# A change to a kernel

A Trainium2 kernel in raw Bass. Each change is traced through the code before it is run; then its result is given, and at the end why.

## The inputs

From the reference program:

~~~python
D_MODEL = 1024
BATCH = 1
SEQ = 256
DEPTH = 2
N_MIXERS = 2
RET_QK_DIM = 256
RET_HEADS = D_MODEL // RET_QK_DIM
RET_V_DIM = 2 * RET_QK_DIM
RET_QK = RET_HEADS * RET_QK_DIM
RET_V = RET_HEADS * RET_V_DIM
RET_CHUNK = 128
ROPE_BASE = 10000.0
DILATED_PAIRS = ((128, 1), (512, 4), (2048, 16))
ATT_GROUPS = 3
ATT_HEAD_DIM = 64
ATT_HEADS = D_MODEL // ATT_HEAD_DIM
ATT_GROUP_W = ATT_HEADS * ATT_HEAD_DIM
BAND_BLOCK = 128
NUM_BUCKETS = 32
MAX_DISTANCE = 2048
D_FF = ((8 * D_MODEL + 3 * 256 - 1) // (3 * 256)) * 256
DEEPNORM_ALPHA = (2 * DEPTH) ** 0.25
DEEPNORM_BETA = (8 * DEPTH) ** -0.25
LN_EPS = 1e-5
GN_EPS = 1e-5
GRID_W = 64
CTX_LEN = 256
N_EVEN = (DEPTH + 1) // 2
N_ODD = DEPTH // 2
C_HYENA = D_MODEL // 2
C_NA = D_MODEL - C_HYENA
NA_HEAD_DIM = 32
NA_HEADS = C_NA // NA_HEAD_DIM
NA_WIN_R = 8
NA_WIN_C = 16
NA_QB = 16
NA_BAND = NA_QB + NA_WIN_C
HYENA_ORDER = 2
HYENA_SHORT = 3
HYENA_EMB = 33
HYENA_BANDS = (HYENA_EMB - 1) // 2
HYENA_FILTER_HID = 64
def setup_inputs(seed=0):
    out = dict(first_inputs(seed))
    for name, value in second_inputs(seed + 1).items():
        if name != "x":
            out[name + "_2"] = value
    return out
def setup_inputs(seed=0):
    import zlib
    import numpy as np
    out = dict(_drawn_inputs(seed))
    spreads = {}
    factors = {'rel_bias': 2.976,
     'hy_f_b1_2': 2.698,
     'hy_f_b2_2': 2.713,
     'hy_f_freq_2': 8.0,
     'na_rpb_2': 2.863,
     'b_router_2': 2.837,
     'final_g_2': 8.535,
     'hy_short_b_2': 2.808}
    for name, (base, spread) in spreads.items():
        noise = np.random.default_rng([zlib.crc32(name.encode()), seed]).standard_normal(out[name].shape)
        drawn = base * np.exp(spread * noise) if base else spread * noise
        out[name] = __import__('jax').numpy.asarray(drawn.astype(out[name].dtype))
    for name, factor in factors.items():
        out[name] = (out[name] * factor).astype(out[name].dtype)
    return out
~~~

## The kernel

This version passes the check below. Parts that the changes do not touch are left out, as marked.

~~~python
from contextlib import ExitStack
import numpy as np
import concourse.bass as bass
from concourse import mybir
F32 = mybir.dt.float32
ALU = mybir.AluOpType
ACT = mybir.ActivationFunctionType
AX_X = mybir.AxisListType.X
P = 128
T = 256
TT = T // P
D = 1024
KD = D // P
# ... lines 14 to 18 left out
ITEMS = 12
SLOT = 2048
BANK = 512
NEG = -1.0e30
# ... lines 23 to 29 left out
WIN_R, WIN_C, GRID_W = 8, 16, 64
HID, EMB = 64, 33
FFN = 2816
EXPERTS, FEXP = 8, 3584
# ... lines 34 to 73 left out
class Signal:
    def __init__(self, sem, stages, credits=0):
        self.sem = sem
        self.base = {}
        total = credits
        for name, count in stages:
            self.base[name] = total
            total += count
    def after(self, stage, k=0):
        return self.base[stage] + k + 1
def att_blocks(h):
    if h >= 12:
        return ()
    first = 9 * (h // 4 + 1) + (0, 3, 5, 7)[h % 4]
    return tuple(range(first, first + (3, 2, 2, 2)[h % 4]))
def build(nc, a, out):
    ctx = ExitStack()
    with ctx:
        def sb(name, shape, dt=F32):
            return ctx.enter_context(nc.sbuf_tensor(name, shape, dt))
        def sem(name):
            return ctx.enter_context(nc.semaphore(name))
        FR = mybir.dt.float32r
        raw3 = sb("raw3", [P, RING, SLOT])
        w_hi = sb("w_hi", [P, SPLIT, HALF], FR)
        w_lo = sb("w_lo", [P, SPLIT, HALF], FR)
        x_hi = sb("x_hi", [P, KD, T], FR)
        x_lo = sb("x_lo", [P, KD, T], FR)
        h_hi = sb("h_hi", [P, KD, T], FR)
        h_lo = sb("h_lo", [P, KD, T], FR)
        x_tok = sb("x_tok", [P, TT, D])
        work = sb("work", [P, TT, D])
        hid = sb("hid", [P, 2304])
        hid_at = nc.sbuf_base - 4 * 2304
        silu_sb = hid[:, 0:1024].rearrange("p (t n) -> p t n", t=2)
        h_tok = hid[:, 1024:2048].rearrange("p (t n) -> p t n", t=2)
        ln_gb = sb("ln_gb", [P, 2, D])
        sq = sb("sq", [P, 5, P])
        cols = sb("cols", [P, N_COLS])
        silu_c = sb("silu_c", [P, KD, 2])
        mod = sb("mod", [P, 4, 24, 2])
        mod_a = sb("mod_a", [P, KD, 2])
# ... lines 116 to 131 stand in the diff
        def over_big(name, at, *shape):
            return nc.alloc_sbuf_tensor_at(name, [P, *shape], FR, offset=big_at + 4 * at)
        ps = ctx.enter_context(nc.psum_tensor("ps", [P, 8, BANK], F32))
        ident, rev, ones, tri, iota = (sq[:, i, :] for i in range(5))
        psf = ps[:, :, :].rearrange("p b n -> p (b n)")
        def carve(at, *shape):
            n = int(np.prod(shape))
# ... lines 139 to 160 left out
        a_q_hi = over_big("a_q_hi", 0, 2, 2 * AG, T)
        a_q_lo = over_big("a_q_lo", 3072, 2, 2 * AG, T)
        a_k_hi = over_big("a_k_hi", 6144, 2, 2 * AG, T)
        a_k_lo = over_big("a_k_lo", 9216, 2, 2 * AG, T)
        a_v = over_big("a_v", 12288, 2, 2, TT, AG * T)
        a_p = hid[:, 0:1152]
# ... lines 167 to 189 left out
        y_rn = hid[:, 0:D].rearrange("p (o c) -> p o c", o=2)
# ... lines 191 to 193 left out
        n_k_hi = over_big("n_k_hi", 10752, 4, 2 * T)
        n_k_lo = over_big("n_k_lo", 12800, 4, 2 * T)
        n_v = over_big("n_v", 14848, 2, 4, HC)
# ... lines 197 to 199 left out
        n_p = hid[:, 0:1024].rearrange("p (t n) -> p t n", t=2)
        n_mask = hid[:, 1024:1280]
        n_mask_fr = nc.alloc_sbuf_tensor_at("n_mask_fr", [P, T], FR, offset=hid_at + 4 * 1280)
        ident_fr = nc.alloc_sbuf_tensor_at("ident_fr", [P, P], FR, offset=hid_at + 4 * 1536)
        n_pt_hi, n_q_hi = (h_hi[:, 4 * i:4 * i + 4, :] for i in range(2))
        n_pt_lo, n_q_lo = (h_lo[:, 4 * i:4 * i + 4, :] for i in range(2))
# ... lines 206 to 209 left out
            return bass.AP(n_bias.tensor, n_bias.offset + start, [[BIG, P], [768 - start, 2], [1, T]])
        f_cs = carve(0, 4, BANK)
        f_a = carve(2048, TT, 4, BANK)
        f_x = carve(6144, KD, T)
        mod_tmp = hid[:, 0:2048].rearrange("p (k t) -> p k t", k=KD)
        m_g = carve(0, 2, KD, P)
        m_yc = carve(2048, D)
# ... lines 217 to 222 stand in the diff
        def raw(s):
            return raw3[:, s, :] if s < RING else m_raw[:, s - RING, :]
        gates_dram = nc.dram_tensor("gate_rows", [1, 4 * D], F32, kind="Internal").ap()
        rows_dram = nc.dram_tensor("bias_rows", [AG * AH, ROWS_W], F32, kind="Internal").ap()
        landed = [sem(f"landed{s}") for s in range(RING_E)]
        ada_in = [sem(f"ada_in{s}") for s in range(ADA_SLOTS)]
        ada_used = sem("ada_used")
# ... lines 230 to 272 left out
        table_ready, ranked = sem("table_ready"), sem("ranked")
        sel_ready = sem("sel_ready")
        gathered = sem("gathered")
        m_tok_turned = sem("m_tok_turned")
        m_tok_saved = sem("m_tok_saved")
        m_g_saved = sem("m_g_saved")
        m_x_high = sem("m_x_high")
        m_x_cut = sem("m_x_cut")
        sel_turned = sem("sel_turned")
        yc_ready = sem("yc_ready")
        scattered = sem("scattered")
# ... lines 284 to 296 left out
        head_saved = Signal(sem("head_saved"), [("att", 2 * AH), ("nat", NH // 2)])
        probs_hi = Signal(sem("probs_hi"), HEADS)
        qkv_hi = sem("qkv_hi")
        att_scaled = sem("att_scaled")
        masked = sem("masked")
        in_hi = sem("in_hi")
        nat_scaled = sem("nat_scaled")
# ... lines 304 to 309 stand in the diff
        route_var = sem("route_var")
        dve_step, act_step = sem("dve_step"), sem("act_step")
        def used(stage, n):
            return SPLIT + 2 * (FIRST_BLOCK[stage] + n) + 2
        block = ctx.enter_context(nc.Block())
        @block.sync
        def _(sp):
            def load(stage, n, src, at=HERE):
# ... lines 318 to 328 left out
                k = src.shape[1]
                sp.dma_start(raw(SLOT_OF[b]).rearrange("p (k w) -> p k w", k=k), src
# ... lines 331 to 337 left out
            def load_glu(stage, units, odd, gate, up, dn, at=HERE):
                def unit(j, n, at):
                    for m, half in ((gate, 0), (gate, 1), (up, 0), (up, 1)):
# ... lines 341 to 404 left out
            sp.wait_ge(table_ready, 1)
            count = sp.value_load(table[0:1, ITEMS - 1:ITEMS], min_val=EXPERTS, max_val=ITEMS - 1)
# ... lines 407 to 409 left out
            for b in range(AHEAD):
                sp.wait_ge(split_ready, count * 84 + (2 * (FIRST_BLOCK["moe"] + b - RING_E) + 2))
# ... lines 412 to 417 left out
        def _(pool):
# ... lines 419 to 425 left out
            pool.dma_start(router_b[:, :], a["b_router_2"].partition_broadcast(P)).then_inc(aux["router"], 16)
# ... lines 427 to 509 left out
        def _(pe):
            mm = nc.tensor.matmul
# ... lines 512 to 517 left out
            def mm3(dst, lhs, rhs, start, stop):
                mm(dst, lhs[0], rhs[0], start=start, stop=False)
                mm(dst, lhs[0], rhs[1], start=False, stop=False)
                return mm(dst, lhs[1], rhs[0], start=False, stop=stop)
            def x_tile(k, t):
                return x_hi[:, k, t * P:(t + 1) * P], x_lo[:, k, t * P:(t + 1) * P]
            def x_all(k):
                return x_hi[:, k, :], x_lo[:, k, :]
# ... lines 526 to 572 left out
            def glu(stage, units, odd, tiles, lhs, at=HERE, per_item=0, after_first=None, in_second=None,
# ... lines 574 to 600 left out
                def unit(u, n, at):
# ... lines 602 to 608 left out
                    if u == 0 and per_item:
                        pe.wait_ge(yc_ready, at.plus(1, 0, 1))
# ... lines 611 to 617 left out
                if per_item:
                    pe.wait_ge(m_g_saved, at.plus(4, 0, 2))
# ... lines 620 to 652 left out
            def modulation(hl, stage):
                bank = 4 + hl % 2
# ... lines 655 to 680 left out
            for h in range(RH):
# ... lines 682 to 691 left out
                for t in range(TT):
                    bank = 1 + (2 * h + t) % 4
# ... lines 694 to 724 left out
            def att_block(n):
                part, bank = n % 9 // 3, 6 + n % 2
# ... lines 727 to 807 left out
            mm(ps[0:HID, 0, 0:T], y_w12[0:EMB, 0, :], y_feat[0:EMB, :], start=True, stop=True).then_inc(hy_pe, 1)
            pe.wait_ge(hy_act, 1)
            mm(ps[0:HID, 1, 0:T], y_w12[0:HID, 1, :], y_arg[0:HID, 2, :], start=True, stop=True).then_inc(hy_pe, 1)
# ... lines 811 to 823 left out
            for o in range(2):
                pe.wait_ge(hy_dve, 13 + o)
                for part in range(2):
                    for f in range(2):
                        bank = 4 * (o % 2) + 2 * part + f
# ... lines 829 to 905 left out
            def nat_scores(h, it):
# ... lines 907 to 912 left out
                mm(ps[:, it, 0:T], ident_fr[:, :], n_mask_fr[:, :], start=False, stop=True).then_inc(scored.sem, 1)
# ... lines 914 to 968 left out
            glu("ffn2", 5, True, TT, x_tile)
# ... lines 970 to 974 left out
            for g in range(4):
                for t in range(TT):
                    q = PROJ_BASE["four_a"] + 2 * g + t
                    pe.wait_ge(proj_saved.sem, q + 1)
                    for k in range(2):
                        last = mm(ps[:, 2 + q % 6, :], f_x[:, 2 * g + k, t * P:(t + 1) * P], f_cs[:, k, :],
# ... lines 981 to 983 left out
            for d in range(KD):
# ... lines 985 to 987 left out
                for part in range(2):
                    for t in range(TT):
                        c = part * T + (d % 2) * P
                        last = mm(ps[:, 2 + q % 6, (d % 2) * T:(d % 2 + 1) * T], f_a[:, t, d // 2, c:c + P],
# ... lines 992 to 996 left out
            wait_acc("fourier")
            for b in range(3):
                accumulate("fourier", b, x_tile, 2 * b, b == 0, False)
            accumulate_last("fourier", 3, x_tile, 6)
            modulation(3, "ffn2")
            modulated_input("m3")
# ... lines 1003 to 1015 stand in the diff
                        k = 4 * (q % 2) + c
# ... lines 1017 to 1023 stand in the diff
            mm(ps[:, 4, 8:16], ones, m0, start=True, stop=False)
            mm(ps[:, 4, 8:16], tri, m1, start=False, stop=True)
# ... lines 1026 to 1033 stand in the diff
                    for t in range(TT):
# ... lines 1035 to 1055 stand in the diff
                    pe.wait_ge(sel_ready, e + 2)
                    pe.wait_ge(yc_ready, e + 1)
                    gather(0, e + 2)
                def next_low():
                    pe.wait_ge(m_g_saved, e * 2 + 3)
                    gather(1, e + 2)
                pe.wait_ge(m_x_high, e + 1)
                pe.wait_ge(m_x_cut, e + 1)
                glu("moe", 7, None, 1, lambda k, t: x_tile(k, 0), at, per_item=7, after_first=next_high,
                    in_second=next_low, after_turn=lambda: scatter(e))
                pe.wait_ge(selg_ready, e + 1)
                for t in range(TT):
                    last = nc.tensor.transpose(ps[:, 6, t * P:(t + 1) * P], m_selg[:, t, :], ident)
                last.then_inc(sel_turned, 1)
            scatter(count, stop=True)
        @block.scalar
        def _(act):
            steps = [0]
            def link(ins):
                steps[0] += 1
                ins.then_inc(act_step, 1)
                act.wait_ge(act_step, steps[0])
            def ahead(stage, n, at=HERE):
# ... lines 1079 to 1081 left out
                for h in range(2):
                    m = 2 * (b) + h
                    act.wait_ge(split_free, at.plus(m + 1, 12, 84))
                    nc.scalar.activation(w_hi[:, m % SPLIT, :], raw(SLOT_OF[b])[:, h * HALF:(h + 1) * HALF], ACT.Copy
                                         ).then_inc(hi_ready, 1)
            def save_fm(stage, n, first_bank=0, k0=0, hi=x_hi, rows=as_rows):
                for q in range(n):
                    act.wait_ge(transposed.sem, transposed.after(stage, q))
                    nc.scalar.activation(rows(hi[:, k0 + 2 * q:k0 + 2 * q + 2, :]),
                                         ps[:, first_bank + q % 4, :].rearrange("p (a i) -> p a i", i=P), ACT.Copy
# ... lines 1092 to 1109 left out
            def glu(stage, units, odd, tiles, at=HERE, per_item=0, after_turn=None, in_second=None,
                    before_last=None):
                def high(u, at, width=4):
                    act.wait_ge(h_turned.sem, at.plus(h_turned.after(stage, u), 1, per_item))
                    src = psf[:, 6 * BANK:6 * BANK + width * tiles * P].rearrange("p (f t) -> p f t", f=width)
                    nc.scalar.activation(h_hi[:, 0:width, 0:tiles * P], src, ACT.Copy).then_inc(h_high.sem, 1)
# ... lines 1116 to 1156 left out
            for b in range(8):
                ahead("ret_in", b)
                act.wait_ge(split_free, used("ret_in", b))
                nc.scalar.activation(r_raw[:, b, :, :].rearrange("p f t -> p (f t)"), ps[:, 2 + (g0 + b) % 6, :],
                                     ACT.Copy).then_inc(proj_saved.sem, 1)
            for nb in range(8):
# ... lines 1163 to 1165 left out
                for t in range(TT):
                    dst = (r_v if nb < 4 else r_gate)[:, t, (nb % 4) * BANK:(nb % 4 + 1) * BANK]
                    nc.scalar.activation(dst, ps[:, 2 + (g0 + 8 + 2 * nb + t) % 6, :],
                                         ACT.Copy if nb < 4 else ACT.Silu).then_inc(proj_saved.sem, 1)
# ... lines 1170 to 1187 left out
            def att_high(n):
# ... lines 1189 to 1193 left out
                src = ps[:, 6 + n % 2, :]
# ... lines 1195 to 1263 left out
            nc.scalar.activation(ident_fr[:, :], ident, ACT.Copy).then_inc(masked, 1)
            def in_bank(g):
                return ps[:, 2 + (PROJ_BASE["w_in"] + g) % 6, :]
            for n in range(2):
                ahead("w_in", n)
                act.wait_ge(split_free, used("w_in", n))
                for f in range(2):
                    nc.scalar.activation(n_k_hi[:, 2 * n + f, :], in_bank(2 * n + f), ACT.Copy).then_inc(in_hi, 1)
# ... lines 1272 to 1274 left out
            for t in range(4):
                nc.scalar.activation(n_v[:, 0, t, :], in_bank(4 + t), ACT.Copy).then_inc(in_hi, 1)
# ... lines 1277 to 1297 left out
            def conv_high(half):
                act.wait_ge(conv_out, 2 * half + 6)
                for c in (2 * half, 2 * half + 1):
                    nc.scalar.activation(x_hi[:, c, :], z[:, c, :], ACT.Copy).then_inc(fm_hi.sem, 1)
# ... lines 1302 to 1306 left out
            def nat_probs(h, it):
# ... lines 1308 to 1311 left out
                nc.scalar.activation(n_pt_hi[:, it * BANK:(it + 1) * BANK], ps[:, 2 + it, :], ACT.Copy
# ... lines 1313 to 1337 left out
            for q in range(8):
                act.wait_ge(banked.sem, banked.after("four_a", q))
                nc.scalar.activation(f_a[:, q % 2, q // 2, :], ps[:, 2 + (PROJ_BASE["four_a"] + q) % 6, :], ACT.Copy
                                     ).then_inc(proj_saved.sem, 1)
            for q in range(4):
                act.wait_ge(banked.sem, banked.after("four_y", q))
                nc.scalar.activation(x_hi[:, 2 * q:2 * q + 2, :], ps[:, 2 + (PROJ_BASE["four_y"] + q) % 6, :], ACT.Copy
                                     ).then_inc(four_hi, 1)
            for b in range(4):
                ahead("fourier", b)
# ... lines 1348 to 1359 stand in the diff
            token_rows(1, m_tok_lo)
            def keep(part, nth):
                act.wait_ge(gathered, 2 * nth - 1 + part)
                nc.scalar.activation(m_g[:, part, :, :].rearrange("p k s -> p (k s)"), psf[:, 0:2 * BANK], ACT.Copy
                                     ).then_inc(m_g_saved, 1)
# ... lines 1365 to 1375 stand in the diff
                    act.wait_ge(split_free, at.plus(used("moe", 37), 0, 84))
                    item_high(e + 2)
                def next_low():
                    act.wait_ge(m_x_cut, e + 1)
                    keep(1, e + 2)
                nc.scalar.activation(stat[:, 27:28], ones[:, 0:1], ACT.Silu)
                glu("moe", 7, False, 1, at, per_item=7, after_turn=lambda: keep(0, e + 2), in_second=next_low,
                    before_last=next_high)
                act.wait_ge(split_free, at.plus(used("moe", 41), 0, 84))
                act.wait_ge(scattered, e + 1)
                nc.scalar.activation(m_yc, ps[:, 0:2, :].rearrange("p b n -> p (b n)"), ACT.Copy)
                act.wait_ge(sel_turned, e + 1)
                nc.scalar.activation(m_selt, ps[:, 6, 0:T], ACT.Copy).then_inc(yc_ready, 1)
            rms("fin", x_tok, x_of("moe", 0))
        @block.vector
        def _(dve):
            V = nc.vector
            steps = [0]
            def link(ins):
                steps[0] += 1
                ins.then_inc(dve_step, 1)
                dve.wait_ge(dve_step, steps[0])
            V.memset(stat[:, 5:6], 0.0).then_inc(split_free, SPLIT)
            V.memset(stat[:, 6:7], 0.0).then_inc(silu_done.sem, 1)
            V.memset(stat[:, 7:8], 0.0).then_inc(h_cut.sem, 1)
            V.memset(stat[:, 2:3], 0.0).then_inc(proj_saved.sem, 6)
            V.memset(stat[:, 4:5], 0.0).then_inc(acc_read.sem, 4)
            def ahead(stage, n, at=HERE):
                b = FIRST_BLOCK[stage] + n + AHEAD
                for h in range(2):
                    m = 2 * (b) + h
                    dve.wait_ge(hi_ready, at.plus(m + 1, 12, 84))
                    V.tensor_tensor(w_lo[:, m % SPLIT, :], raw(SLOT_OF[b])[:, h * HALF:(h + 1) * HALF],
                                    w_hi[:, m % SPLIT, :].bitcast(F32), ALU.subtract).then_inc(split_ready, 1)
# ... lines 1410 to 1416 left out
            def layer_norm(stage, xs, n, acc):
                def add(t):
                    for half in range(2):
                        c = slice(half * 512, half * 512 + 512)
                        V.scalar_tensor_tensor(work[:, t, c], x_tok[:, t, c], ALPHA, ps[:, 2 * t + half, :],
                                               ALU.mult, ALU.add).then_inc(acc_read.sem, 1)
# ... lines 1423 to 1429 left out
                def normalise(t):
# ... lines 1431 to 1434 left out
                    V.scalar_tensor_tensor(x_tok[:, t, :], work[:, t, :], stat[:, 22 + t:23 + t], ln_gb[:, 1, :],
                                           ALU.mult, ALU.add).then_inc(x_ready.sem, 1)
# ... lines 1437 to 1446 left out
            def rms_scale(stage, src, dst):
                for t in range(TT):
                    dve.wait_ge(squares.sem, squares.after(stage, t))
                    V.tensor_scalar(stat[:, 16 + t:17 + t], stat[:, 24 + t:25 + t], 1.0 / D, RMS_EPS, ALU.mult,
                                    ALU.add).then_inc(moments.sem, 1)
# ... lines 1452 to 1496 left out
            def ada_add(hl, i, ctx=0):
# ... lines 1498 to 1510 left out
                if i % 2 and (ctx or hl or b >= 8):
                    dve.wait_ge(ada_step, done[0])
                    V.memset(stat[:, 8:9], 0.0).then_inc(ada_used, 1)
# ... lines 1514 to 1525 left out
            def glu(stage, units, odd, tiles, at=HERE, per_item=0, in_first=None, after_first=None,
# ... lines 1527 to 1531 left out
                def low(u, at, width=4):
                    dve.wait_ge(h_high.sem, at.plus(h_high.after(stage, u), 1, per_item))
                    src = psf[:, 6 * BANK:6 * BANK + width * tiles * P].rearrange("p (f t) -> p f t", f=width)
                    V.tensor_tensor(h_lo[:, 0:width, 0:tiles * P], src, h_hi[:, 0:width, 0:tiles * P].bitcast(F32),
                                    ALU.subtract).then_inc(h_cut.sem, 1)
# ... lines 1537 to 1579 left out
            def save_modulation(hl):
                dve.wait_ge(ada_turned, hl + 1)
                n = 1 if hl else 2
                src = ps[:, 4 + hl % 2, 0:48].rearrange("p (f c) -> p f c", c=2)
                V.tensor_tensor(mod[:, hl, 0:16, 0:n], src[:, 0:16, 0:n],
                                b_ada[:, hl, 0:16].unsqueeze(2).broadcast_to([P, 16, n]), ALU.add)
                V.tensor_copy(mod[:, hl, 16:24, 0:1], src[:, 16:24, 0:1]).then_inc(ada_saved, 1)
# ... lines 1587 to 1610 left out
            def group_norm(u):
                h, t = u // 2, u % 2
                bank = 1 + u % 4
# ... lines 1614 to 1651 left out
            def att_low(n):
# ... lines 1653 to 1655 left out
                src = ps[:, 6 + n % 2, :]
# ... lines 1657 to 1751 left out
            for o in range(2):
                V.tensor_tensor(y_abs[:, :, 2 * o, :], y_h[:, :, 2 * o, :], y_h[:, :, 2 * o + 1, :], ALU.add)
                V.tensor_tensor(y_abs[:, :, 2 * o + 1, :], y_h[:, :, 2 * o, :], y_h[:, :, 2 * o + 1, :],
                                ALU.subtract).then_inc(hy_dve, 1)
# ... lines 1756 to 1763 left out
            V.memset(stat[:, 1:2], 0.0).then_inc(hy_dve, 1)
# ... lines 1765 to 1789 left out
            def z_sides(i):
                ahead("w_in", 6 + i)
                dve.wait_ge(in_hi, 10 + i + 1)
                src = ps[:, 5 + i % 2, :].rearrange("p (f t) -> p f t", f=2)
# ... lines 1794 to 1803 left out
            def conv_spectrum(s):
# ... lines 1805 to 1815 left out
                V.tensor_tensor(v_im, v_im, w_im, ALU.add).then_inc(conv_y, 1)
# ... lines 1817 to 1833 left out
            def nat_max(h, it):
# ... lines 1835 to 1840 left out
                V.tensor_tensor_reduce(n_p[:, it, :].rearrange("p (a n) -> p a n", a=2),
                                       ps[:, it, :].rearrange("p (a n) -> p a n", a=2), n_bias_of(h, it),
                                       -1.0, 3.0e38, ALU.add, ALU.min, a_stat[:, it, h:h + 1]).then_inc(negmax.sem, 1)
# ... lines 1844 to 1848 left out
            def nat_save(quad):
                dve.wait_ge(mixed.sem, mixed.after("nat", 8 * quad + 7))
                src = ps[:, 4, :].rearrange("p (h t a c) -> p h t c a", h=4, t=2, a=2)
                for it in range(2):
                    V.reduce_sum(work[:, it, quad * P:(quad + 1) * P].rearrange("p (h c) -> p h c", h=4),
                                 src[:, :, it, :, :], AX_X).then_inc(head_saved.sem, 1)
# ... lines 1855 to 1877 left out
            for t in range(TT):
                w = work[:, t, 0:HC].rearrange("p (h c) -> p h c", h=NH)
                V.tensor_tensor(w, w, a_stat[:, 4 + t, :].unsqueeze(2).broadcast_to([P, NH, NHD]), ALU.mult
# ... lines 1881 to 1886 left out
            modulate("m1", x_tok, 1, 0, x_hi, x_lo)
# ... lines 1888 to 1892 left out
            for q in range(4):
                dve.wait_ge(four_hi, q + 1)
                c = slice(2 * q, 2 * q + 2)
                V.tensor_tensor(x_lo[:, c, :], ps[:, 2 + (PROJ_BASE["four_y"] + q) % 6, :]
                                .rearrange("p (k t) -> p k t", k=2), x_hi[:, c, :].bitcast(F32), ALU.subtract
                                ).then_inc(proj_saved.sem, 1)
            for b in range(3):
                ahead("fourier", b)
            residual("fourier", "fourier", used("fourier", 3), 2)
            save_modulation(3)
# ... lines 1903 to 1983 stand in the diff
            def select(at_item):
                for t in range(TT):
                    ins = V.tensor_scalar(m_sel[:, t, :], iota, pos_flat[:, bass.ds(at_item + t * ITEMS, 1)], None,
                                          ALU.is_equal)
                ins.then_inc(sel_ready, 1)
            def select_weighted(at_item):
                for t in range(TT):
                    ins = V.tensor_scalar(m_selg[:, t, :], iota, pos_flat[:, bass.ds(at_item + t * ITEMS, 1)],
                                          gate_flat[:, bass.ds(at_item + t * ITEMS, 1)], ALU.is_equal, ALU.mult)
                ins.then_inc(selg_ready, 1)
# ... lines 1994 to 2001 stand in the diff
                    dve.wait_ge(gathered, e * 2 + 2)
                    select(e + 1)
                def weights():
                    dve.wait_ge(m_x_cut, e + 1)
                    select_weighted(e)
                def finish():
                    dve.wait_ge(split_free, at.plus(used("moe", 37), 0, 84))
                    item_low(e + 2)
                glu("moe", 7, False, 1, at, per_item=7, in_first=next_rows, after_first=weights, before_last=finish)
            link(V.memset(stat[:, 0:1], 0.0))
            dve.wait_ge(ln_in, 32 * 8)
            link(V.tensor_tensor(ln_gb[:, 0, :], ln_gb[:, 0, :], ln_gb[:, 1, :], ALU.add))
            dve.wait_ge(scattered, count + 1)
            for t in range(TT):
                for half in range(2):
                    c = slice(half * BANK, half * BANK + BANK)
                    ins = V.tensor_tensor(work[:, t, c], ps[:, (2, 3, 5, 7)[2 * t + half], :], ln_gb[:, 0, c], ALU.mult)
                link(ins)
                V.tensor_tensor(x_tok[:, t, :], x_tok[:, t, :], work[:, t, :], ALU.add).then_inc(x_summed.sem, 1)
# ... lines 2021 to 2024 left out
def constants():
    f32 = np.float32
    k = {}
    k["squares"] = np.stack([np.eye(P), np.eye(P)[::-1], np.ones((P, P)),
                           np.triu(np.ones((P, P)), 1), np.tile(np.arange(P), (P, 1))], 1).astype(f32)
# ... lines 2030 to 2038 left out
    big = exact + (np.log(np.maximum(dist, 1).astype(f32) / f32(exact)) / f32(np.log(MAX_DIST / exact))
                   * f32(BUCKETS - exact)).astype(np.int32)
# ... lines 2041 to 2059 left out
    mask = np.where((cc >= start) & (cc < start + WIN_C), 0.0, NEG)
# ... lines 2061 to 2104 left out
    ins = {n: nc.dram_tensor(f"in_{n}", v.shape, _mybir.dt.float32, kind="ExternalInput").ap()
           for n, v in arrays.items()}
# ... lines 2107 to 2110 left out
~~~

## The check

Each version is built for the chip and then run in the instruction-level simulator with its race detector on. The run must end, and the outputs must be finite and agree with the reference within bounds. A version can fail by a data race, a semaphore race, a deadlock, NaN or inf, wrong values, a read of memory that it has not written, or a refusal by the build. The simulator fills memory that was never written with NaN and refuses most reads of bytes that still belong to an earlier tile.

## Change 1, to the kernel above

~~~diff
--- before.py
+++ after.py
@@ -116,16 +116,15 @@
         stat = sb("stat", [P, 64])
         router_w = sb("router_w", [P, KD, EXPERTS])
         router_b = sb("router_b", [P, EXPERTS])
-        router_hi = sb("router_hi", [P, KD, EXPERTS], FR)
-        router_lo = sb("router_lo", [P, KD, EXPERTS], FR)
+        router_cols = sb("router_cols", [P, KD, 2 * EXPERTS], FR)
         route = sb("route", [P, TT, 4, EXPERTS])
         over = sb("over", [P, 4, EXPERTS])
         item_pos = sb("item_pos", [P, TT, ITEMS])
         item_gate = sb("item_gate", [P, TT, ITEMS])
         table_f = sb("table_f", [P, ITEMS])
         table = sb("table", [P, ITEMS], mybir.dt.int32)
-        pairs = sb("pairs", [P, 2, EXPERTS, EXPERTS])
-        gates = sb("gates", [P, TT, EXPERTS])
+        lower = sb("lower", [P, EXPERTS, EXPERTS])
+        both_parts = sb("both_parts", [P, EXPERTS])
         BIG = 20032
         big = sb("big", [P, BIG])
         big_at = nc.sbuf_base - 4 * BIG
@@ -217,6 +216,15 @@
         m_sel = over_big("m_sel", 3072, TT, P)
         m_selg = carve(3328, TT, P)
         m_selt = carve(3584, T)
+        m_zero = h_lo[:, 0:2, :].rearrange("p k t -> p (k t)")
+        logits_t = hid[0:2 * EXPERTS, 2048:2304]
+        r_pairs = hid[:, 0:256].rearrange("p (t e f) -> p t e f", t=TT, e=EXPERTS)
+        r_masked = hid[:, 256:288].rearrange("p (t c e) -> p t c e", t=TT, c=2)
+        r_over = hid[:, 288:312].rearrange("p (r e) -> p r e", r=3)
+        r_over_e = hid[:, 312:336].rearrange("p (r e) -> p r e", r=3)
+        r_slots = hid[:, 336:384].rearrange("p (t r e) -> p t r e", t=TT, r=3)
+        r_later = hid[:, 384:400].rearrange("p (t e) -> p t e", t=TT)
+        r_full = hid[:, 400:464].rearrange("p (e f) -> p e f", e=EXPERTS)
         m_tok_hi = over_big("m_tok_hi", 4096, TT, D)
         m_tok_lo = over_big("m_tok_lo", 6144, TT, D)
         m_raw = carve(12288, RING_E - RING, SLOT)
@@ -304,6 +312,7 @@
         hy_pe, hy_dve, hy_act = sem("hy_pe"), sem("hy_dve"), sem("hy_act")
         tok_saved = sem("tok_saved")
         router_cut = sem("router_cut")
+        logits_kept = sem("logits_kept")
         selg_ready = sem("selg_ready")
         conv_f, conv_y, conv_t, conv_out = sem("conv_f"), sem("conv_y"), sem("conv_t"), sem("conv_out")
         routed, route_exp = sem("routed"), sem("route_exp")
@@ -1003,13 +1012,13 @@
             pe.wait_ge(fm_saved.sem, fm_saved.after("m3", 3))
             pe.wait_ge(router_cut, 2)
             pe.wait_ge(ada_saved, 4)
-            for t in range(TT):
+            for part in range(2):
                 for k in range(KD):
-                    last = mm3(ps[:, 4 + t, 0:EXPERTS], x_tile(k, t), (router_hi[:, k, :], router_lo[:, k, :]),
-                               k == 0, k == KD - 1)
+                    last = mm(ps[0:2 * EXPERTS, 4, 0:T], router_cols[:, k, :], x_all(k)[part],
+                              start=part == 0 and k == 0, stop=part == 1 and k == KD - 1)
             last.then_inc(routed, 1)
-            def token_rows(part, src):
-                for q in range(4):
+            def token_rows(part, src, first=0, end=4):
+                for q in range(first, end):
                     if part:
                         pe.wait_ge(m_tok_saved, q + 1)
                     for c in range(4):
@@ -1017,7 +1026,13 @@
                         last = nc.tensor.transpose(ps[:, q, c * P:(c + 1) * P],
                                                    src[:, k, q // 2 * P:(q // 2 + 1) * P].bitcast(F32), ident)
                     last.then_inc(m_tok_turned, 1)
-            token_rows(0, x_hi)
+            token_rows(0, x_hi, 0, 1)
+            pe.wait_ge(logits_kept, 1)
+            for t in range(TT):
+                last = mm(ps[:, 5, t * EXPERTS:(t + 1) * EXPERTS], logits_t[:, t * P:(t + 1) * P],
+                          both_parts[0:2 * EXPERTS, :], start=True, stop=True)
+            last.then_inc(routed, 1)
+            token_rows(0, x_hi, 1, 4)
             pe.wait_ge(ranked, 1)
             m0, m1 = route[:, 0, 1, :], route[:, 1, 1, :]
             mm(ps[:, 4, 0:8], tri, m0, start=True, stop=True)
@@ -1026,8 +1041,6 @@
             mm(ps[:, 4, 16:24], ones, m0, start=True, stop=False)
             mm(ps[:, 4, 16:24], ones, m1, start=False, stop=True).then_inc(routed, 1)
             token_rows(1, x_lo)
-            pe.wait_ge(table_ready, 1)
-            count = pe.value_load(table[0:1, ITEMS - 1:ITEMS], min_val=EXPERTS, max_val=ITEMS - 1)
             def gather(part, nth):
                 src = (m_tok_hi, m_tok_lo)[part]
                 for k in range(KD):
@@ -1035,21 +1048,24 @@
                         last = mm(psf[:, k * P:(k + 1) * P], src[:, t, k * P:(k + 1) * P], m_sel[:, t, :],
                                   start=t == 0, stop=t == TT - 1)
                 last.then_inc(gathered, 1)
-            def scatter(nth, start=False, stop=False):
+            def scatter(nth, stop=False):
                 pe.wait_ge(yc_ready, nth + 1)
                 for t in range(TT):
                     for half in range(2):
                         bank = (2, 3, 5, 7)[2 * t + half]
                         last = mm(ps[:, bank, :], m_selt[:, t * P:(t + 1) * P], m_yc[:, half * 512:half * 512 + 512],
-                                  start=start, stop=stop)
-                if not start:
-                    last.then_inc(scattered, 1)
+                                  start=False, stop=stop)
+                last.then_inc(scattered, 1)
             pe.wait_ge(m_tok_saved, 8)
-            scatter(0, start=True)
             pe.wait_ge(sel_ready, 1)
             gather(0, 1)
+            pe.wait_ge(yc_ready, 1)
+            for bank in (2, 3, 5, 7):
+                mm(ps[:, bank, :], m_zero[:, 0:P], m_zero, start=True, stop=False)
             pe.wait_ge(m_g_saved, 1)
             gather(1, 1)
+            pe.wait_ge(table_ready, 1)
+            count = pe.value_load(table[0:1, ITEMS - 1:ITEMS], min_val=EXPERTS, max_val=ITEMS - 1)
             with pe.Fori(0, count) as e:
                 at = At(None, e)
                 def next_high():
@@ -1348,12 +1364,13 @@
             rms("m3", x_tok, x_of("fourier", 0))
             save_modulated("m3")
             act.wait_ge(aux["router"], 32)
-            nc.scalar.activation(router_hi[:, :, :], router_w[:, :, :], ACT.Copy).then_inc(router_cut, 1)
+            nc.scalar.activation(router_cols[:, :, 0:EXPERTS], router_w[:, :, :], ACT.Copy).then_inc(router_cut, 1)
             def token_rows(part, dst):
                 for q in range(4):
                     act.wait_ge(m_tok_turned, 4 * part + q + 1)
                     nc.scalar.activation(dst[:, q // 2, q % 2 * BANK:(q % 2 + 1) * BANK], ps[:, q, :], ACT.Copy
                                          ).then_inc(m_tok_saved, 1)
+            nc.scalar.activation(stat[:, 28:29], ones[:, 0:1], ACT.Exp)
             token_rows(0, m_tok_hi)
             act.wait_ge(route_var, 1)
             nc.scalar.activation(stat[:, 50:52], stat[:, 48:50], ACT.Exp).then_inc(route_exp, 1)
@@ -1365,11 +1382,13 @@
             def item_high(nth):
                 act.wait_ge(m_g_saved, 2 * nth - 1)
                 nc.scalar.activation(x_hi[:, :, 0:P], m_g[:, 0, :, :], ACT.Copy).then_inc(m_x_high, 1)
+            act.wait_ge(gathered, 1)
+            nc.scalar.activation(x_hi[:, :, 0:P], psf[:, 0:2 * BANK].rearrange("p (k s) -> p k s", k=KD), ACT.Copy
+                                 ).then_inc(m_g_saved, 1)
+            act.wait_ge(m_g_saved, 1)
+            nc.scalar.activation(stat[:, 28:29], ones[:, 0:1], ACT.Silu).then_inc(m_x_high, 1)
             act.wait_ge(table_ready, 1)
             count = act.value_load(table[0:1, ITEMS - 1:ITEMS], min_val=EXPERTS, max_val=ITEMS - 1)
-            keep(0, 1)
-            keep(1, 1)
-            item_high(1)
             with act.Fori(0, count) as e:
                 at = At(None, e)
                 def next_high():
@@ -1903,81 +1922,98 @@
             ahead("fourier", 3)
             modulate("m3", x_tok, 3, 0, x_hi, x_lo)
             dve.wait_ge(router_cut, 1)
-            V.tensor_tensor(router_lo[:, :, :], router_w[:, :, :], router_hi[:, :, :].bitcast(F32), ALU.subtract
-                            ).then_inc(router_cut, 1)
+            V.tensor_tensor(router_cols[:, :, EXPERTS:], router_w[:, :, :],
+                            router_cols[:, :, 0:EXPERTS].bitcast(F32), ALU.subtract).then_inc(router_cut, 1)
+            V.tensor_tensor(both_parts[0:2 * EXPERTS, :], ident[0:2 * EXPERTS, 0:EXPERTS],
+                            ident[0:2 * EXPERTS, EXPERTS:2 * EXPERTS], ALU.add)
+            V.memset(lower[:, :, :], 0.0)
+            V.memset(m_yc, 0.0)
+            link(V.memset(m_selt, 0.0))
+            V.tensor_copy(m_zero, m_yc[:, 0:BANK]).then_inc(yc_ready, 1)
+            for e in range(1, EXPERTS):
+                V.memset(lower[:, e, 0:e], 1.0)
+            V.memset(item_pos[:, :, ITEMS - 1:ITEMS], -1.0)
+            V.memset(item_gate[:, :, ITEMS - 1:ITEMS], 0.0)
+            link(V.tensor_copy(table_f[:, 0:EXPERTS], iota[:, 0:EXPERTS]))
             dve.wait_ge(routed, 1)
-            for t in range(TT):
-                link(V.tensor_tensor(route[:, t, 0, :], ps[:, 4 + t, 0:EXPERTS], router_b[:, :], ALU.add))
-            link(V.memset(pairs[:, 1, :, :], 0.0))
-            for e in range(1, EXPERTS):
-                ins = V.memset(pairs[:, 1, e, 0:e], 1.0)
-            link(ins)
+            V.tensor_copy(logits_t, ps[0:2 * EXPERTS, 4, 0:T]).then_inc(logits_kept, 1)
+            dve.wait_ge(routed, 2)
+            logit, mask = route[:, :, 0, :], route[:, :, 1, :]
+            link(V.tensor_tensor(logit, ps[:, 5, 0:2 * EXPERTS].rearrange("p (t e) -> p t e", t=TT),
+                                 router_b[:, :].unsqueeze(1).broadcast_to([P, TT, EXPERTS]), ALU.add))
             for t in range(TT):
                 lf = route[:, t, 0, :].unsqueeze(1).broadcast_to([P, EXPERTS, EXPERTS])
                 le = route[:, t, 0, :].unsqueeze(2).broadcast_to([P, EXPERTS, EXPERTS])
-                link(V.tensor_tensor(pairs[:, 0, :, :], lf, le, ALU.is_equal))
-                link(V.tensor_tensor(pairs[:, 0, :, :], pairs[:, 0, :, :], pairs[:, 1, :, :], ALU.mult))
-                link(V.reduce_sum(route[:, t, 1, :], pairs[:, 0, :, :], AX_X))
-                link(V.tensor_tensor(pairs[:, 0, :, :], lf, le, ALU.is_gt))
-                link(V.reduce_sum(route[:, t, 2, :], pairs[:, 0, :, :], AX_X))
-                link(V.tensor_tensor(route[:, t, 1, :], route[:, t, 1, :], route[:, t, 2, :], ALU.add))
-                link(V.tensor_scalar(route[:, t, 2, :], route[:, t, 1, :], 0.0, None, ALU.is_equal))
-                link(V.tensor_scalar(route[:, t, 3, :], route[:, t, 1, :], 1.0, None, ALU.is_equal))
-                link(V.tensor_tensor(pairs[:, 0, 0, :], route[:, t, 2, :], route[:, t, 0, :], ALU.mult))
-                link(V.reduce_sum(stat[:, 52:53], pairs[:, 0, 0, :], AX_X))
-                link(V.tensor_tensor(pairs[:, 0, 0, :], route[:, t, 3, :], route[:, t, 0, :], ALU.mult))
-                link(V.reduce_sum(stat[:, 53:54], pairs[:, 0, 0, :], AX_X))
-                ins = V.tensor_tensor(stat[:, 48 + t:49 + t], stat[:, 53:54], stat[:, 52:53], ALU.subtract)
-                if t == 0:
-                    link(ins)
-            ins.then_inc(route_var, 1)
+                V.tensor_tensor(r_pairs[:, t, :, 0:EXPERTS], lf, le, ALU.is_equal)
+                ins = V.tensor_tensor(r_pairs[:, t, :, EXPERTS:], lf, le, ALU.is_gt)
+            link(ins)
+            for t in range(TT):
+                ins = V.tensor_tensor(r_pairs[:, t, :, 0:EXPERTS], r_pairs[:, t, :, 0:EXPERTS], lower[:, :, :], ALU.mult)
+            link(ins)
+            rank = over[:, 0:TT, :]
+            link(V.reduce_sum(rank, r_pairs, AX_X))
+            V.tensor_scalar(mask, rank, 1.5, None, ALU.is_lt).then_inc(ranked, 1)
+            for c in range(2):
+                ins = V.tensor_scalar(route[:, :, 2 + c, :], rank, float(c), None, ALU.is_equal)
+            link(ins)
+            for c in range(2):
+                ins = V.tensor_tensor(r_masked[:, :, c, :], route[:, :, 2 + c, :], logit, ALU.mult)
+            link(ins)
+            first, second = stat[:, 52:54], stat[:, 54:56]
+            for c in range(2):
+                ins = V.reduce_sum((first, second)[c], r_masked[:, :, c, :], AX_X)
+            link(ins)
+            V.tensor_tensor(stat[:, 48:50], second, first, ALU.subtract).then_inc(route_var, 1)
+            dve.wait_ge(routed, 3)
+            link(V.scalar_tensor_tensor(r_later, ps[:, 4, 0:2 * EXPERTS].rearrange("p (t e) -> p t e", t=TT), 1.0, mask,
+                                        ALU.add, ALU.mult))
+            link(V.tensor_scalar(item_pos[:, :, 0:EXPERTS], r_later, -1.0, None, ALU.add))
+            pos_rows = item_pos[:, :, :].rearrange("p t e -> p (t e)")
+            for t in range(TT):
+                ins = V.tensor_scalar(m_sel[:, t, :], iota, pos_rows[:, t * ITEMS:t * ITEMS + 1], None, ALU.is_equal)
+            ins.then_inc(sel_ready, 1)
             dve.wait_ge(route_exp, 1)
             link(V.tensor_scalar(stat[:, 54:56], stat[:, 50:52], 1.0, None, ALU.add))
             link(V.reciprocal(stat[:, 56:58], stat[:, 54:56]))
             link(V.tensor_tensor(stat[:, 58:60], stat[:, 50:52], stat[:, 56:58], ALU.mult))
             for t in range(TT):
-                link(V.tensor_scalar(gates[:, t, :], route[:, t, 2, :], stat[:, 56 + t:57 + t], None, ALU.mult))
-                ins = V.scalar_tensor_tensor(gates[:, t, :], route[:, t, 3, :], stat[:, 58 + t:59 + t], gates[:, t, :],
-                                             ALU.mult, ALU.add)
-                if t == 0:
-                    link(ins)
+                ins = V.tensor_scalar(item_gate[:, t, 0:EXPERTS], route[:, t, 2, :], stat[:, 56 + t:57 + t], None, ALU.mult)
             link(ins)
             for t in range(TT):
-                ins = V.tensor_tensor(route[:, t, 1, :], route[:, t, 2, :], route[:, t, 3, :], ALU.add)
-            ins.then_inc(ranked, 1)
-            dve.wait_ge(routed, 2)
-            counts = over[:, 0, :]
+                gate = item_gate[:, t, 0:EXPERTS]
+                ins = V.scalar_tensor_tensor(gate, route[:, t, 3, :], stat[:, 58 + t:59 + t], gate, ALU.mult, ALU.add)
+            link(ins)
+            counts = over[:, 2, :]
             link(V.tensor_scalar(counts, ps[:, 4, 16:24], float(P), None, ALU.is_gt))
-            for t in range(TT):
-                link(V.tensor_scalar(over[:, 2, :], ps[:, 4, 8 * t:8 * t + 8], 1.0, None, ALU.add))
-                link(V.tensor_tensor(over[:, 2, :], over[:, 2, :], route[:, t, 1, :], ALU.mult))
-                link(V.tensor_scalar(item_pos[:, t, 0:EXPERTS], over[:, 2, :], -1.0, None, ALU.add))
-                link(V.tensor_copy(item_gate[:, t, 0:EXPERTS], gates[:, t, :]))
-                V.memset(item_pos[:, t, ITEMS - 1:ITEMS], -1.0)
-                link(V.memset(item_gate[:, t, ITEMS - 1:ITEMS], 0.0))
             of = counts.unsqueeze(1).broadcast_to([P, EXPERTS, EXPERTS])
-            link(V.tensor_tensor(pairs[:, 0, :, :], of, pairs[:, 1, :, :], ALU.mult))
-            link(V.reduce_sum(over[:, 1, :], pairs[:, 0, :, :], AX_X))
-            link(V.tensor_copy(table_f[:, 0:EXPERTS], iota[:, 0:EXPERTS]))
-            for r in range(ITEMS - 1 - EXPERTS):
-                q = EXPERTS + r
-                link(V.tensor_scalar(over[:, 3, :], over[:, 1, :], float(r), None, ALU.is_equal))
-                link(V.tensor_tensor(over[:, 3, :], over[:, 3, :], counts, ALU.mult))
-                link(V.tensor_tensor(over[:, 2, :], over[:, 3, :], iota[:, 0:EXPERTS], ALU.mult))
-                link(V.reduce_sum(table_f[:, q:q + 1], over[:, 2, :], AX_X))
-                for t in range(TT):
-                    link(V.tensor_scalar(over[:, 2, :], item_pos[:, t, 0:EXPERTS], -float(P), None, ALU.add))
-                    link(V.tensor_tensor(over[:, 2, :], over[:, 2, :], over[:, 3, :], ALU.mult))
-                    link(V.reduce_sum(item_pos[:, t, q:q + 1], over[:, 2, :], AX_X))
-                    link(V.tensor_tensor(over[:, 2, :], gates[:, t, :], over[:, 3, :], ALU.mult))
-                    link(V.reduce_sum(item_gate[:, t, q:q + 1], over[:, 2, :], AX_X))
-            link(V.reduce_sum(table_f[:, ITEMS - 1:ITEMS], counts, AX_X))
+            link(V.tensor_tensor(r_full, of, lower[:, :, :], ALU.mult))
+            link(V.reduce_sum(over[:, 3, :], r_full, AX_X))
+            link(V.tensor_tensor(r_over, over[:, 3, :].unsqueeze(1).broadcast_to([P, 3, EXPERTS]),
+                                 iota[:, 0:3].unsqueeze(2).broadcast_to([P, 3, EXPERTS]), ALU.is_equal))
+            link(V.tensor_tensor(r_over, r_over, counts.unsqueeze(1).broadcast_to([P, 3, EXPERTS]), ALU.mult))
+            link(V.tensor_tensor(r_over_e, r_over, iota[:, 0:EXPERTS].unsqueeze(1).broadcast_to([P, 3, EXPERTS]),
+                                 ALU.mult))
+            V.reduce_sum(table_f[:, EXPERTS:ITEMS - 1], r_over_e, AX_X)
+            V.reduce_sum(table_f[:, ITEMS - 1:ITEMS], counts, AX_X)
+            link(V.tensor_scalar(r_later, item_pos[:, :, 0:EXPERTS], -float(P), None, ALU.add))
             link(V.tensor_scalar(table_f[:, ITEMS - 1:ITEMS], table_f[:, ITEMS - 1:ITEMS], float(EXPERTS), None,
                                  ALU.add))
             V.tensor_copy(table[:, :], table_f[:, :]).then_inc(table_ready, 1)
+            for t in range(TT):
+                ins = V.tensor_tensor(r_slots[:, t, :, :], r_over, r_later[:, t, :].unsqueeze(1)
+                                      .broadcast_to([P, 3, EXPERTS]), ALU.mult)
+            link(ins)
+            link(V.reduce_sum(item_pos[:, :, EXPERTS:ITEMS - 1], r_slots, AX_X))
+            for t in range(TT):
+                ins = V.tensor_tensor(r_slots[:, t, :, :], r_over, item_gate[:, t, 0:EXPERTS].unsqueeze(1)
+                                      .broadcast_to([P, 3, EXPERTS]), ALU.mult)
+            link(ins)
+            link(V.reduce_sum(item_gate[:, :, EXPERTS:ITEMS - 1], r_slots, AX_X))
+            dve.wait_ge(gathered, 2)
+            V.tensor_copy(x_lo[:, :, 0:P], psf[:, 0:2 * BANK].rearrange("p (k s) -> p k s", k=KD)).then_inc(m_x_cut, 1)
+            dve.wait_ge(m_x_cut, 1)
+            V.memset(stat[:, 3:4], 0.0).then_inc(m_g_saved, 1)
             dve.wait_ge(table_ready, 1)
-            link(V.memset(m_yc, 0.0))
-            V.memset(m_selt, 0.0).then_inc(yc_ready, 1)
             count = dve.value_load(table[0:1, ITEMS - 1:ITEMS], min_val=EXPERTS, max_val=ITEMS - 1)
             pos_flat = item_pos[:, :, :].rearrange("p t e -> p (t e)")
             gate_flat = item_gate[:, :, :].rearrange("p t e -> p (t e)")
@@ -1994,8 +2030,6 @@
             def item_low(nth):
                 dve.wait_ge(m_g_saved, 2 * nth)
                 V.tensor_copy(x_lo[:, :, 0:P], m_g[:, 1, :, :]).then_inc(m_x_cut, 1)
-            select(0)
-            item_low(1)
             with dve.Fori(0, count) as e:
                 at = At(None, e)
                 def next_rows():
~~~

### Trace

1. Hunks in order.
- Buffers: `router_hi`, `router_lo`, `pairs`, `gates` go; `router_cols` [128,8,16] float32r, `lower`, `both_parts` come.
- Views: `m_zero` over `h_lo[:, 0:2, :]` (512 columns); `logits_t` = `hid[0:16, 2048:2304]`; `r_*` over `hid[:, 0:464]`.
- Semaphore `logits_kept`.
- PE: router product into bank 4, logits turned into bank 5, `routed` gains an increment; `count` load moved; `scatter(0, start=True)` replaced by zero matmuls on banks 2, 3, 5, 7 after `gather(0, 1)`.
- ACT: copy into `router_cols`; Exp warm-up; direct copy of banks 0-1 into `x_hi`; `keep(0,1)`, `keep(1,1)`, `item_high(1)` removed.
- DVE: routing rewritten; `m_sel` written early; direct copy into `x_lo`; `select(0)`, `item_low(1)` removed.

2. Operands. The router matmul has `router_cols[:, k, :]` [128,16] stationary and `x_all(k)[part]` [128,256] moving, both float32r, output [16,256] in bank 4, one group of 16 matmuls. The turn has lhsT [16,128] and rhs [16,8], both fp32 from partition 0. `both_parts[p,e]` = ident[p,e] + ident[p,8+e], so hi and lo rows add. Both turns use `start=True, stop=True` on disjoint columns of bank 5; nothing accumulates, so the cleared bits do no harm. `m_zero` is float32r on both sides and is written under that type by `V.tensor_copy`. No DVE instruction takes two PSUM inputs. `r_pairs` is 2×8×16 = 256 columns, matching its view.

3. Counts.
- `routed`: 1 router, 2 turn, 3 ranks; DVE waits 1, 2, 3.
- `yc_ready`: still one increment before the loop.
- `sel_ready`: 1 from the early `m_sel`; `select(e + 1)` gives e+2.
- `m_g_saved`: 1 from the ACT copy, 2 from the DVE memset; `keep(0, 2)` gives 3, as `e * 2 + 3` asks at e = 0.
- `m_x_high`, `m_x_cut`: 1 each before the loop.
- `scattered`: unchanged, since the start call never incremented.

Can ACT's next increment come before the memset's? `keep(0, 2)` needs `gathered` 3, issued inside the PE loop after `pe.wait_ge(m_x_cut, e + 1)`. The memset is the DVE instruction directly after `dve.wait_ge(m_x_cut, 1)`, and PE must still run a unit first. The body of `At.plus` is left out; the totals equal the old ones.

4. Cycles? PE waits `logits_kept` ← DVE waits `routed` 1, already posted. DVE's `gathered` 2 ← PE `gather(1, 1)` ← `m_g_saved` 1 ← ACT `gathered` 1 ← `sel_ready` 1, posted before DVE's `route_exp` wait. ACT posts `route_exp` before `token_rows(1, ...)`. `table_ready` precedes DVE's `gathered` wait. Every wait is reachable.

5. Bank 4. DVE reads it for `logits_t`; PE overwrites it only after `pe.wait_ge(ranked, 1)`, and has already waited on `logits_kept` 1. The rank results are read after `routed` 3. The `counts` read of `ps[:, 4, 16:24]` is linked before `table_ready`, which PE now waits on before its loop, so later bank 4 writes are held.

6. Zero matmuls. Banks 2 and 3: the ACT copies of `token_rows(1)` are covered by `pe.wait_ge(m_tok_saved, 8)`. Bank 5: DVE's linked read of the logits precedes `sel_ready` 1, which PE waits on. Bank 7: earlier readers precede the `fm_saved`/`ada_saved` waits as before. Each matmul writes all 128 partitions × 512 columns with `start=True`, so the bits are set and `scatter(0)` adds onto zero. `m_zero` is covered by `yc_ready` 1. Its source `m_yc` is memset two instructions earlier, with `link` on the following memset; the Trainium skill, "PSUM — Partial Sum Buffer", gives VectorE a strict FIFO queue and increments on completion, so the link covers both. ACT's later write of `h_hi` and DVE's of `h_lo` follow `h_turned`, posted by later PE instructions.

7. The moved memsets. `m_yc` = `carve(2048, D)` (2048-3072) and `m_selt` (3584-3840) overlap `f_a` (2048-6144). Is `f_a` still read? PE reads it in the four_y stage; DVE waited `four_hi` 4, and ACT's copy waited on `banked` for that stage. `f_x` and `m_raw` lie above 6144. `m_sel` (3072-3328) is written later still. Closed by `dve.wait_ge(four_hi, q + 1)`. `m_zero` overwrites `h_lo`, last read by PE in ffn2, ahead of the same chain.

8. `hid`. `r_*` overlaps `mod_tmp` (0-2048). The modulate code is left out; the first `r_pairs` write comes after `routed` 2, and PE posted that after `fm_saved.after("m3", 3)`, which ends the m3 path. `logits_t` sits beyond 2048. In the loop ACT writes `silu_sb` over `r_*`: PE enters only after `m_x_cut` 1, posted after the last linked `r_slots` read.

9. Same-engine neighbours on DVE.
- `both_parts`, `lower` zero: before the `m_selt` link; the ones and `table_f` before the next link, which precedes `logits_kept`.
- `rank` linked, then `mask` (increments `ranked`), then route 2 and 3 linked. `mask` is read after `routed` 3.
- `first`/`second` linked; the subtract reads `stat[54:56]`, which is overwritten only after `route_exp` 1, itself behind `route_var` 1.
- `rank` takes `over[0:2]`, `counts` `over[2]`, prefix `over[3]`: no overlap.
- Two unlinked `reduce_sum` into `table_f` are followed by the link on `r_later`, before the add reads column 11. The old `r_later` read was linked.
- `r_slots` is rewritten after the linked reduce.
- `m_sel` reads `item_pos` columns 0 and 12 after their link; later writes go to columns 8-10 and 20-22.

10. ACT neighbours. `stat[:, 28:29]` is written by Exp and later by Silu; `m_tok_saved` increments of later ACT copies reach PE, then `gathered` 1 returns, which orders the two. An earlier user of column 28 is not printed: `squares` uses 24-25, `normalise` 22-23. The `x_hi[:, :, 0:P]` write follows `gathered` 1, after PE's router and `token_rows(0)` reads. `gather(1, 1)` waits `m_g_saved` 1 before overwriting banks 0-1. DVE's read of those banks follows `gathered` 2, so ACT and DVE never meet there. `x_lo` is written after `token_rows(1)` finished, and the next PE write to banks 0-1 follows `m_x_cut` 1.

11. Values. Rank = ties below plus greater logits, over 16 columns; `is_lt 1.5` picks ranks 0 and 1. `r_later` = (position+1)·mask, minus 1 gives −1 for unchosen tokens. Slot r of `r_over` marks the overflowing expert with prefix r, as before. One change: item 1's high part now goes from fp32 PSUM straight to float32r; it is a selection of values already float32r, so it is exact. The router gains the lo×lo term, which only adds accuracy.

12. Weighing. No certain fault appears: counts match, no cycle, operands legal. Riskiest accesses are the zero matmul on bank 5, closed by `pe.wait_ge(sel_ready, 1)`, and the early memsets over `f_a`, closed by `four_hi`. Residual risk lies in unprinted waits inside `glu` and in the new DVE source of `m_g_saved` 2. The forecast is a pass.

Verdict before the run: it passes the check (chance of passing: 66 in 100).

### Result

The version passed the check. It also gave the right result on a Trainium2 chip.

## Why change 1 passed

A near version read memory that it had not written, or went out of bounds:

~~~text
RuntimeError: Attempt to read data for sbuf tensor big (id: 34) accessed memory that's potentially conflicting with
  - m_zero_60 (line 132, 
~~~

From that version to this one:

~~~diff
--- before.py
+++ after.py
@@ -217,5 +217,5 @@
         m_selg = carve(3328, TT, P)
         m_selt = carve(3584, T)
-        m_zero = over_big("m_zero", 2048, BANK)
+        m_zero = h_lo[:, 0:2, :].rearrange("p k t -> p (k t)")
         logits_t = hid[0:2 * EXPERTS, 2048:2304]
         r_pairs = hid[:, 0:256].rearrange("p (t e f) -> p t e f", t=TT, e=EXPERTS)
@@ -1062,5 +1062,5 @@
             pe.wait_ge(yc_ready, 1)
             for bank in (2, 3, 5, 7):
-                mm(ps[:, bank, :], m_zero[:, 0:P], m_zero[:, :], start=True, stop=False)
+                mm(ps[:, bank, :], m_zero[:, 0:P], m_zero, start=True, stop=False)
             pe.wait_ge(m_g_saved, 1)
             gather(1, 1)
@@ -1930,5 +1930,5 @@
             V.memset(m_yc, 0.0)
             link(V.memset(m_selt, 0.0))
-            V.tensor_copy(m_zero[:, :], m_yc[:, 0:BANK]).then_inc(yc_ready, 1)
+            V.tensor_copy(m_zero, m_yc[:, 0:BANK]).then_inc(yc_ready, 1)
             for e in range(1, EXPERTS):
                 V.memset(lower[:, e, 0:e], 1.0)
~~~

The change needed a float32r block of zeros to open the accumulation groups in banks 2, 3, 5 and 7, and the weakest point was where that block lives. The near version used `over_big("m_zero", 2048, BANK)`, a second tensor laid over words 2048 to 2560 of `big`. Those words are the first half of `m_yc = carve(2048, D)`, words 2048 to 3072. `V.tensor_copy(m_zero[:, :], m_yc[:, 0:BANK])` wrote them under the name `m_zero`.

The deciding rule comes from the message: a read under the name `big` is refused where the bytes may belong to `m_zero_60`. The reading instruction is not named. It is likely a reader of `m_yc`, the matmul in `scatter`.

This version sets `m_zero = h_lo[:, 0:2, :].rearrange("p k t -> p (k t)")`, 2 × 256 = 512 columns. That is a view of a tensor already float32r, with no second name and no overlap with `m_yc`. The copy writes it before `pe.wait_ge(yc_ready, 1)` passes, and `h_lo` is rewritten only after `h_high`, behind later PE work. The printed `over_big` tensors beside it, `m_sel` at 3072 to 3328, `m_tok_hi` at 4096 to 6144 and `m_tok_lo` at 6144 to 8192, miss `m_yc`, `m_selg` and `m_selt`.

This version also ran right on the chip; no chip run of the near version is shown.

The trace in hindsight. Steps 2, 6 and 7 decided it: they found `m_zero` written under its own type, covered by `yc_ready` 1, and lying in `h_lo`. The trace never named the alias rule, and step 12 ranked bank 5 and `f_a` above the placement of `m_zero`. Step 3 left the `m_g_saved` question half closed on the unprinted `At.plus`. Step 6 (bank 7, the source of `h_turned`), step 7 (last reader of `h_lo`), step 8 (`modulate`) and step 10 (other users of `stat` column 28) rested on left-out lines. The pass settles these for the checker, along with the doubts on the waits in `glu` and on the DVE source of `m_g_saved` 2.

To carry over. When a change adds a tensor with `over_big` or `alloc_sbuf_tensor_at`, set its word range against every `carve` view still read afterwards, since the simulator refuses a read under the old name once the bytes may belong to the new one. A view of an idle tensor of the wanted dtype raises no such conflict, provided its last reader and next writer are ordered.
